# A change to a kernel

A Trainium2 kernel in raw Bass. Each change is traced through the code before it is run; then its result is given, and at the end why.

## The inputs

From the reference program:

~~~python
D_MODEL = 1024
BATCH = 1
SEQ = 512
DEPTH = 2
HEAD_DIM = 64
QBLOCK = 128
N_A = 8
N_B = 8
N_B_KV = 2
WINDOW = 128
N_C = 8
N_IDX = 8
D_IDX = 32
TOPK_MAX = 256
N_D = 8
Q_LORA = 256
KV_LORA = 128
QK_NOPE = 64
QK_ROPE = 32
V_DIM = 64
ROPE_THETA = 10000.0
REL_BUCKETS = 32
REL_MAX_EXACT = 16
REL_MAX_DIST = 128
REL_SLOTS = N_B + N_C
D_FF = 4 * D_MODEL
EPS = 1e-6
EVEN_SIZES = (N_A * HEAD_DIM, N_A * HEAD_DIM, N_A * HEAD_DIM, N_A,
              N_B * HEAD_DIM, N_B_KV * HEAD_DIM, N_B_KV * HEAD_DIM)
EVEN_IN = sum(EVEN_SIZES)
EVEN_OUT = N_A * HEAD_DIM + N_B * HEAD_DIM
ODD_SIZES = (N_C * HEAD_DIM, HEAD_DIM, HEAD_DIM,
             N_IDX * D_IDX, D_IDX, N_IDX,
             Q_LORA, KV_LORA, QK_ROPE)
ODD_IN = sum(ODD_SIZES)
ODD_OUT = N_C * HEAD_DIM + N_D * V_DIM
kernel_name = "hybrid_fox_swa_dsa_mla_trunk"
_drawn_inputs = setup_inputs
def setup_inputs(seed: int = 0) -> dict:
    key = jax.random.key(seed)
    ks = jax.random.split(key, 20)
    NE = (DEPTH + 1) // 2
    NO = DEPTH // 2
    f32 = jnp.float32
    def nrm(k, shape, fan_in):
        return jax.random.normal(k, shape, f32) * (fan_in ** -0.5)
    def gain(k, shape):
        return 1.0 + 0.02 * jax.random.normal(k, shape, f32)
    return {
        "x": jax.random.normal(ks[0], (BATCH, SEQ, D_MODEL), f32),
        "norm_mix_e": gain(ks[1], (NE, D_MODEL)),
        "w_in_e": nrm(ks[2], (NE, D_MODEL, EVEN_IN), D_MODEL),
        "b_forget": 2.0 + 0.5 * jax.random.normal(ks[3], (NE, N_A), f32),
        "sink_logits": 0.5 * jax.random.normal(ks[4], (NE, N_B), f32),
        "w_out_e": nrm(ks[5], (NE, EVEN_OUT, D_MODEL), EVEN_OUT),
        "norm_mix_o": gain(ks[6], (NO, D_MODEL)),
        "w_in_o": nrm(ks[7], (NO, D_MODEL, ODD_IN), D_MODEL),
        "norm_cq": gain(ks[8], (NO, Q_LORA)),
        "norm_ckv": gain(ks[9], (NO, KV_LORA)),
        "w_uq": nrm(ks[10], (NO, Q_LORA, N_D * (QK_NOPE + QK_ROPE)), Q_LORA),
        "w_ukv": nrm(ks[11], (NO, KV_LORA, N_D * (QK_NOPE + V_DIM)), KV_LORA),
        "w_out_o": nrm(ks[12], (NO, ODD_OUT, D_MODEL), ODD_OUT),
        "norm_mlp": gain(ks[13], (DEPTH, D_MODEL)),
        "w_mlp1": nrm(ks[14], (DEPTH, D_MODEL, D_FF), D_MODEL),
        "w_mlp2": nrm(ks[15], (DEPTH, D_FF, D_MODEL), D_FF),
        "rel_bias": 0.5 * jax.random.normal(ks[16], (REL_BUCKETS, REL_SLOTS), f32),
        "norm_final": gain(ks[17], (D_MODEL,)),
    }
def setup_inputs(seed=0):
    import zlib
    import numpy as np
    out = dict(_drawn_inputs(seed))
    spreads = {}
    factors = {'norm_mix_e': 4.436,
     'sink_logits': 8.0,
     'norm_mix_o': 5.97,
     'norm_cq': 8.0,
     'norm_ckv': 8.0,
     'norm_final': 2.868}
    for name, (base, spread) in spreads.items():
        noise = np.random.default_rng([zlib.crc32(name.encode()), seed]).standard_normal(out[name].shape)
        drawn = base * np.exp(spread * noise) if base else spread * noise
        out[name] = __import__('jax').numpy.asarray(drawn.astype(out[name].dtype))
    for name, factor in factors.items():
        out[name] = (out[name] * factor).astype(out[name].dtype)
    return out
~~~

## The kernel

This version passes the check below. Parts that the changes do not touch are left out, as marked.

~~~python
from contextlib import ExitStack
import numpy as np
import concourse.bass as bass
from concourse import mybir
F32 = mybir.dt.float32
F32R = mybir.dt.float32r
BF16 = mybir.dt.bfloat16
ALU = mybir.AluOpType
ACT = mybir.ActivationFunctionType
AX = mybir.AxisListType
P = 128
D = 1024
KT = D // P
S = 512
NQ = S // P
# ... lines 16 to 20 left out
HD = 64
NH = 8
W = 128
N_IDX, D_IDX = 8, 32
# ... lines 25 to 28 left out
ROPE = 32
# ... lines 30 to 32 left out
C_LEN, B_LEN = S + P - 1, 2 * W + P - 1
# ... lines 34 to 67 left out
NORM_TILES = (KT, KT, KT, 2, 1, KT, KT)
SQ_BEFORE = {k: sum(NORM_TILES[1:i]) for i, k in enumerate(NORMS)}
ADD_BEFORE = {k: sum(n - 1 for m, n in zip(NORMS[1:i], NORM_TILES[1:i]) if m != "cq") for i, k in enumerate(NORMS)}
XG_BEFORE = {"mix_e": 0, "mlp0": KT, "mix_o": 2 * KT, "mlp1": 3 * KT, "final": 4 * KT}
def slab_plan():
    def pair(i):
        return [(f"ka{i}", 512 + P * i), (f"qa{i}", P * i), (f"va{i}", 1024 + P * i)]
    even = pair(0)[:1] + [("fa", 1536)] + pair(0)[1:] + pair(1) + pair(2)[:2] + pair(3)[:1] + pair(2)[2:] + pair(3)[1:2] \
        + [("kb", 2056)] + pair(3)[2:] + [("qb0", 1544), ("vb", 2184)] + [(f"qb{i}", 1544 + P * i) for i in range(1, 4)]
    odd = [("nar", 896), ("qi0", 640), ("qi1", 768), ("cq0", 936), ("cq1", 1064), ("ckv", 1192), ("kv", 512)] \
        + [(f"qc{i}", P * i) for i in range(4)]
    return even, odd
EVEN, ODD = slab_plan()
EVEN_AT = {e[0]: n for n, e in enumerate(EVEN)}
FA = EVEN_AT["fa"]
LEAD = 5
SLABS_AT = {-2: (5,), -1: (6, 7), 0: (8,), 1: (9,), 2: (10, 11), 3: (12,), 4: (13, 14), 5: (15,), 6: (16,), 7: (17,), 9: (18,)}
V_INSIDE = (3, 6, 10, 13)
SPARE_STEP = 12
OUT_TILES_AT = {10: ((0, 0, 1),), 11: ((0, 1, 2),), 12: ((0, 2, 3),), 13: ((0, 3, 4),), 14: ((0, 4, 6),), 15: ((1, 0, 3),)}
# ... lines 88 to 94 stand in the diff
N_MLP0 = N_OUT0 + KT
N_IN1 = N_MLP0 + 2 * KT * GROUPS
N_OUT1 = N_IN1 + len(ODD)
N_MLP1 = N_OUT1 + KT
N_END = N_MLP1 + 2 * KT * GROUPS
NAR = N_IN1
W_SPARE1 = N_OUT1 + 2
GAIN = {"mix_e": 0, "mlp0": 8, "mix_o": 16, "mlp1": 24, "final": 32, "cq": 40, "ckv": 42}
N_GAIN = 43
def trunk(nc, x, norm_mix_e, w_in_e, b_forget, sink_logits, w_out_e, norm_mix_o, w_in_o, norm_cq, norm_ckv,
          w_uq, w_ukv, w_out_o, norm_mlp, w_mlp1, w_mlp2, rel_bias, norm_final,
          c_onehot, c_fixed, c_rope, out):
    with ExitStack() as ctx:
        def sb(name, shape, dt=F32):
            return ctx.enter_context(nc.sbuf_tensor(name, shape, dt))
        def sem(name):
            return ctx.enter_context(nc.semaphore(name))
        bank = [ctx.enter_context(nc.psum_tensor(f"bank{i}", [P, 512], F32)) for i in range(8)]
        bias_rows = nc.dram_tensor("bias_rows", (2 * NH, 1024), F32, kind="Internal").ap()
# ... lines 114 to 138 left out
        probs = sb("probs", [P, 2, 1280])
        probT_h = sb("probT_h", [P, 1280], F32R)
        probT_l = sb("probT_l", [P, 1280], F32R)
        score = sb("score", [P, 1152])
# ... lines 143 to 151 left out
        widx = sb("widx", [P, NQ, N_IDX])
        best8 = sb("best8", [P, 3, 8])
        fin = sb("fin", [P, 4, NQ])
        x_sums = sb("x_sums", [P, NQ])
        spare = sb("spare", [P, 1])
        at = [0]
# ... lines 158 to 161 left out
        def tiles(n, w=S):
# ... lines 163 to 165 left out
        def pair_slot():
            return {"q": tiles(2), "q2": tiles(2), "k1": tiles(2), "k2": tiles(2), "v": tiles(NQ, 2 * P)}
        pairs = [pair_slot(), pair_slot()]
        kb = (tiles(2), tiles(2))
        vb = tiles(NQ, 2 * P)
        qb = [tiles(2), tiles(2)]
        at[0] = slots_from
        att_b = (tiles(4), tiles(4))
        w_spare = (take(1024), take(1024))
        at[0] = 0
        hid = (tiles(KT), tiles(KT))
        at[0] += 2048
        xn = (tiles(KT), tiles(KT))
        at[0] = 0
        qd = (tiles(2), tiles(2))
        kd = (tiles(2), tiles(2))
        vd = tiles(NQ, 2 * NH * HD)
        wuq = (tiles(2, 1024), tiles(2, 1024))
        wuk = (take(512), take(512))
        wuv = (take(512), take(512))
        cq = (tiles(2), tiles(2))
        ckv = (take(S), take(S))
        kc = (take(S), take(S))
        vc = tiles(NQ, P)
        w_spare1 = (wuq[0][:, 0, :], wuq[0][:, 1, :])
        qi = (qd[0], qd[1])
# ... lines 192 to 200 stand in the diff
        x_tok = [(praw[:, 0:512], praw[:, 512:1024]), (praw[:, 1024:1536], praw[:, 1536:2048]),
                 (tbuf_flat[:, 0:512], tbuf_flat[:, 512:1024]), (score[:, 0:512], score[:, 512:1024])]
        x_rows = (praw[:, 0:1024], praw[:, 1024:2048], tbuf_flat, score[:, 0:1024])
        otok = praw[:, 0:2048].rearrange("p (a n) -> p a n", a=2)
        qc_raw = [rope[:, :], strip_raw[:, 0, :], strip_raw[:, 1, :], rstd[:, :]]
        diag = [sqsum, sq[:, 1, :]]
        onehot = strip_raw[0:BUCKETS + 1, :, :].rearrange("p a b -> p (a b)")
        bias_out = strip_raw[0:2 * NH, :, :].rearrange("p a b -> p (a b)")
        g_rows = rstd_q[0:N_GAIN, 0:P]
        table = rstd_k[0:BUCKETS + 1, 2 * P:2 * P + 2 * NH]
        w_scaled = rstd_q[0:N_IDX, :]
        kr64 = strip_raw[0:64, 1, :]
        raw_loaded = [sem("raw_loaded0"), sem("raw_loaded1")]
        fixed_loaded = sem("fixed_loaded")
        gains_loaded = sem("gains_loaded")
        setup_loaded = sem("setup_loaded")
        x_loaded = [sem(f"x_loaded{a}") for a in range(NQ)]
        x_turned = sem("x_turned")
        x_copied_a = sem("x_copied_a")
# ... lines 220 to 229 left out
        slab_taken = sem("slab_taken")
# ... lines 231 to 276 left out
        low_lo = sem("low_lo")
        wi_scaled = sem("wi_scaled")
        wi_turned = sem("wi_turned")
        widx_ready = sem("widx_ready")
        idx_ready = sem("idx_ready")
        relu_ready = sem("relu_ready")
        idx_added = sem("idx_added")
# ... lines 284 to 290 left out
        qi_lo = sem("qi_lo")
# ... lines 292 to 324 left out
        def weights_of(n):
            def block(w, col, width=P, row=0, rows=D):
                return w[row:row + rows, col:col + width].rearrange("(k p) n -> p k n", p=P)
# ... lines 328 to 430 left out
        def low_pieces():
# ... lines 432 to 434 left out
            for k in range(2):
                src, dst = columns(uq_raw[:, k, :], 96), [columns(wuq[a][:, k, :], P) for a in range(2)]
                for odd in range(2):
                    r = HD * (1 - odd)
                    for d0, d1, c0 in ((HD * odd, HD * odd + HD, 0), (r, r + 32, 64), (r + 32, r + 48, 80), (r + 48, r + 64, 64)):
                        pieces.append((src[:, odd::2, c0:c0 + d1 - d0], [t[:, odd::2, d0:d1] for t in dst]))
            for w, c in ((wuk, slice(0, HD)), (wuv, slice(HD, P))):
                pieces.append((columns(ukv_raw, P)[:, :, c], [columns(w[a], HD) for a in range(2)]))
            return pieces
        N_LOW = len(low_pieces())
# ... lines 445 to 448 left out
        def _(sp):
            def load_slab(n, src=None):
# ... lines 451 to 453 left out
                if n == NAR:
                    w = w_in_o[0]
                    dst = raw[:, n % 2, :].rearrange("p (k n) -> p k n", k=KT)
                    for c0, c1, d0 in ((896, 960, 0), (1320, 1352, 64), (1336, 1352, 96), (1320, 1336, 112)):
                        sp.dma_start(dst[:, :, d0:d0 + c1 - c0],
                                     w[:, c0:c1].rearrange("(k p) n -> p k n", p=P)).then_inc(raw_loaded[n % 2], 16)
# ... lines 460 to 482 left out
            def load_strip(j):
# ... lines 484 to 486 left out
                if attention(j) == "B":
                    row, off, width, c0 = j % NH, C_LEN, 2 * W, 2
                else:
                    row, off, width, c0 = NH + j % NH, 0, S, 0
                src = bias_rows[row:row + 1, off:off + width + P - 1]
                src = bass.AP(src.tensor, src.offset, [[1, P], [1, width]])
                sp.dma_start(strip_raw[:, slot, c0:c0 + width], src).then_inc(strip_loaded[slot], 16)
            for a in range(NQ):
# ... lines 495 to 530 left out
            for a in range(NQ):
# ... lines 532 to 537 left out
        def _(pe):
            mm = nc.tensor.matmul
            def product(dst, lhs, rhs, start=True, stop=True, check=True):
                mm(dst, lhs[0], rhs[0], start=start, stop=False, skip_group_check=not check)
                mm(dst, lhs[0], rhs[1], start=False, stop=False, skip_group_check=not check)
                return mm(dst, lhs[1], rhs[0], start=False, stop=stop, skip_group_check=not check)
            def slab(n, slot, dst, acts, tile_wait=None, width=P, norm_part=None, after=KT - 1, hooks={}):
                pe.wait_ge(w_hi, n + 1)
                pe.wait_ge(w_lo, n + 1)
                for k in range(KT):
                    if tile_wait:
                        tile_wait(k)
                    cols = slice(width * k, width * (k + 1))
                    last = product(dst, (wh[:, slot, cols], wl[:, slot, cols]), (acts[0][:, k, :], acts[1][:, k, :]),
# ... lines 552 to 558 left out
            def slab_tiles(n, ks, whole, act=lambda a, k: (xh, xl)[a][:, k, :]):
                pe.wait_ge(w_hi, n + 1)
                pe.wait_ge(w_lo, n + 1)
                for k in ks:
                    cols = slice(P * k, P * (k + 1))
                    w = weights(n)
                    last = product(pj(n)[:, :], (w[0][:, cols], w[1][:, cols]), (act(0, k), act(1, k)),
# ... lines 566 to 568 left out
            def sum_squares(norm):
# ... lines 570 to 574 left out
                for a in range(NQ):
                    last = mm(bank[0][:, a:a + 1], sqsum[:, P * a:P * (a + 1)], ones[:, 0:1], start=True, stop=second is None)
                    if second is not None:
                        last = mm(bank[0][:, a:a + 1], second[:, P * a:P * (a + 1)], ones[:, 0:1], start=False, stop=True)
                last.then_inc(sum_ready, 1)
            def spread(norm):
                pe.wait_ge(diag_ready, NORMS.index(norm) + 1)
                mm(bank[0][:, :], ones[:, :], sq[:, 0, :], start=True, stop=True).then_inc(spread_done, 1)
            def turn_values(n, b):
                pe.wait_ge(slab_taken, n + 1)
                for a in range(NQ):
# ... lines 586 to 588 left out
            def mlp_group(n0, H0, norm, g):
                base = n0 + 16 * g
                for s in range(2 * KT):
                    n = base + s
                    pe.wait_ge(slab_taken, n - 3)
# ... lines 594 to 604 left out
            def scores(j):
# ... lines 606 to 624 left out
                for i, (blk, b, col, width, _) in enumerate(units(j)):
# ... lines 626 to 628 left out
                    qs = slice(P * blk, P * (blk + 1))
                    last_in_bank = i + 1 == len(units(j)) or units(j)[i + 1][1] != b
                    if kind == "B":
# ... lines 632 to 634 left out
                        c0 = 0 if width == 258 else 128
                        if c0 == 0:
                            mm(dst, flip_r[:, :], strip_h[:, slot, 0:258], start=True, stop=False)
                            mm(dst, flip_r[:, :], strip_l[:, slot, 0:258], start=False, stop=False)
                        else:
                            mm(dst[:, 0:2], flip_r[:, :], strip_h[:, slot, 0:2], start=True, stop=False)
                            mm(dst[:, 0:2], flip_r[:, :], strip_l[:, slot, 0:2], start=False, stop=True)
                            mm(dst[:, 2:130], flip_r[:, :], strip_h[:, slot, 130:258], start=True, stop=False)
                            mm(dst[:, 2:130], flip_r[:, :], strip_l[:, slot, 130:258], start=False, stop=False)
                        k0 = max(blk - 1, 0) * P
                        ks = slice(k0, k0 + width - 2)
                        qh = qb[t % 2][:, h % 2, qs]
                        mm(dst[:, 2:width], qh, kb[0][:, kv, ks], start=False, stop=False)
                        last = mm(dst[:, 2:width], qh, kb[1][:, kv, ks], start=False, stop=True)
                    else:
                        dst = bank[b][:, col:col + width]
                        if kind == "A":
                            own, e = pairs[(h // 2) % 2], h % 2
                            mm(dst, own["q"][:, e, qs], own["k1"][:, e, 0:width], start=True, stop=False)
                            mm(dst, own["q2"][:, e, qs], own["k2"][:, e, 0:width], start=False, stop=False)
                            last = mm(dst[:, P * blk:P * (blk + 1)], ident_b[:, :], causal[:, :], start=False, stop=True)
                        elif kind == "D":
                            product(dst, (qd[0][:, slot, qs], qd[1][:, slot, qs]),
                                    (kd[0][:, slot, 0:width], kd[1][:, slot, 0:width]), start=True, stop=False)
                            last = mm(dst[:, P * blk:P * (blk + 1)], ident_b[:, :], causal[:, :], start=False, stop=True)
                        else:
                            t = h // 2
                            off = S - width
                            mm(dst, flip_r[:, :], strip_h[:, slot, off:S], start=True, stop=False)
                            mm(dst, flip_r[:, :], strip_l[:, slot, off:S], start=False, stop=False)
                            if blk:
                                c0, w = SC[blk]
                                mm(dst, ident_b[:, :], mask_c[:, c0:c0 + w], start=False, stop=False)
                            q = (xh, xl)[h % 2][:, t, qs]
                            mm(dst, q, kc[0][:, 0:width], start=False, stop=False)
                            last = mm(dst, q, kc[1][:, 0:width], start=False, stop=True)
# ... lines 671 to 678 left out
            def turn_probs(j, parts_of=lambda kind: range(4)):
                slot = j % 2
                if j == 0:
                    pe.wait_ge(slab_taken, 3)
                if j == 2 * NH:
                    pe.wait_ge(slab_taken, N_OUT1)
# ... lines 685 to 690 left out
                for i in parts_of(attention(j)):
# ... lines 692 to 694 left out
                    for q in range(q0, q0 + nq, P):
# ... lines 696 to 702 left out
                        if j >= 2 * NH:
                            done = mm(dst, probs[:, slot, c:c + P], diag[slot][:, q:q + P], start=True, stop=True)
                        else:
                            done = nc.tensor.transpose(dst, probs[:, slot, c:c + P], ident[:, :])
                    if i + 1 == len(parts) or parts[i + 1][1] != b:
                        done.then_inc(pt_ready, 1)
            def values_of(j, dst, stationary, check=True):
                for i, (kt, b, col, q0, nq) in enumerate(pt_parts(j)):
# ... lines 711 to 713 left out
                    mm(out_q, stationary(kt), probT_h[:, pc:pc + nq], start=i == 0, stop=False, skip_group_check=not check)
                    last = mm(out_q, stationary(kt), probT_l[:, pc:pc + nq], start=False, stop=i == 3,
                              skip_group_check=not check)
                last.then_inc(o_ready, 1)
            def values(j):
                h = j % NH
                if attention(j) == "D":
# ... lines 721 to 723 left out
                    for i, (kt, b, col, q0, nq) in enumerate(pt_parts(j)):
# ... lines 725 to 727 left out
                        last = product(dst[:, q0:q0 + nq], (vd[:, kt, c:c + HD], vd[:, kt, c + HD:c + P]),
# ... lines 729 to 745 left out
            def latent_query(h):
                if h == 0:
                    pe.wait_ge(p_lo, SPLIT0 + 4)
                    pe.wait_ge(low_lo, N_LOW)
                else:
                    pe.wait_ge(dq_taken, h)
                if h == 2:
                    pe.wait_ge(slab_taken, N_IN1 + 8)
                if h >= 3 and h % 2:
                    pe.wait_ge(dk_taken, (h + 1) // 2)
                for k in range(2):
                    last = product(query_bank(h)[:, :],
# ... lines 758 to 760 left out
            def latent_keys(t):
# ... lines 762 to 765 left out
                product(key_bank(t)[:, :], (wuk[0][:, P * t:P * (t + 1)], wuk[1][:, P * t:P * (t + 1)]),
# ... lines 767 to 779 left out
            def first_slab(n, norm_part=None, after=KT - 1):
                if n >= 4:
                    pe.wait_ge(slab_taken, n - 1 if n >= 6 else n - 3)
                if n >= 6 and is_v(n - 2):
                    pe.wait_ge(p_lo, placed(n - 2))
                rows = HD if n == FA else P
                slab(n, n % 2, pj(n)[0:rows, :], (xh, xl), (lambda k: pe.wait_ge(xg_lo, k + 1)) if n == 0 else None,
                     width=rows, norm_part=norm_part, after=after)
            def turn_own(n):
                pe.wait_ge(slab_taken, n + 1)
                for a in range(NQ):
                    last = nc.tensor.transpose(pj(n)[:, P * a:P * (a + 1)], tbuf[:, n % 2, P * a:P * (a + 1)], ident[:, :])
                last.then_inc(vt_ready, 1)
            def first_out_tiles(i, k0, k1):
                if i < 2:
                    pe.wait_ge(slab_taken, N_OUT0 - 1 + i)
# ... lines 796 to 829 left out
            def out_projection(n0, last):
# ... lines 831 to 838 left out
                for n in range(n0 + 2, n0 + KT):
                    if n >= n0 + 4:
                        pe.wait_ge(slab_taken, n - 3)
# ... lines 842 to 844 left out
            for a in range(NQ):
# ... lines 846 to 855 left out
            def bias_products():
                pe.wait_ge(setup_loaded, 16 * N_SETUP)
                for c in range(2):
                    last = mm(bank[1 + c][0:2 * NH, :], table, onehot[:, 512 * c:512 * (c + 1)], start=True, stop=True)
# ... lines 860 to 868 left out
                first_step(s)
            first_out_tiles(0, KT - 1, KT)
            first_out_tiles(1, KT - 1, KT)
            first_out_tiles(2, 1, KT)
            for n in range(N_OUT0 + 3, N_OUT0 + KT):
                if n >= N_OUT0 + 4:
                    pe.wait_ge(slab_taken, n - 3)
                else:
                    pe.wait_ge(o_sum, 2 * NH)
                slab_tiles(n, range(KT), range(KT), att)
            mlp(N_MLP0, 0, "mlp0")
            def input_slab(i, hooks={}):
                n = N_IN1 + i
                pe.wait_ge(slab_taken, n - 3)
                slab(n, n % 2, pj(n)[:, :], (xh, xl), (lambda k: pe.wait_ge(xg_lo, 2 * KT + k + 1)) if i == 0 else None,
                     hooks=hooks)
            input_slab(0, {4: lambda: sum_squares("mix_o")})
            input_slab(1, {3: lambda: spread("mix_o")})
            input_slab(2)
            pe.wait_ge(slab_taken, N_IN1)
            slab_tiles(N_IN1 + 3, range(2), range(KT))
            pe.wait_ge(wi_scaled, 1)
            for a in range(NQ):
# ... lines 892 to 913 stand in the diff
            slab_tiles(N_IN1 + 5, range(2, KT), range(KT))
            def latent_values(a):
                if a == 0:
                    pe.wait_ge(p_lo, SPLIT0 + 3)
                    pe.wait_ge(low_lo, N_LOW)
                if a >= 2:
# ... lines 920 to 926 stand in the diff
            def first_latents():
                heads(2 * NH, 4 * NH, steps1[:1])
            input_slab(6, {2: lambda: sum_squares("cq")})
            input_slab(7, {1: lambda: spread("cq"), 6: cq_read})
            pe.wait_ge(widx_ready, 1)
            turn_values(N_IN1 + 6, 3)
            input_slab(8, {1: lambda: spread("ckv"), 6: first_latents})
            latent_values(0)
            latent_values(1)
            input_slab(9, {4: lambda: heads(2 * NH, 4 * NH, steps1[1:2])})
            latent_values(2)
            latent_values(3)
            input_slab(10, {4: lambda: heads(2 * NH, 4 * NH, steps1[2:3])})
            heads(2 * NH, 4 * NH, steps1[3:-1])
            out_projection(N_OUT1, 32)
            mlp(N_MLP1, KT * GROUPS, "mlp1")
            pe.wait_ge(slab_taken, N_END)
            sum_squares("final")
            pe.wait_ge(xg_hi, XG_BEFORE["final"] + KT)
            for a in range(NQ):
# ... lines 947 to 955 left out
        def _(act):
            def copy(dst, src, scale=1.0):
                return nc.scalar.activation(dst, src, ACT.Copy, scale=scale)
# ... lines 959 to 967 left out
            def split_slab(n):
                if n < N_END:
                    split(n % 2, raw_count(n), n - 1 if n >= 2 else None)
# ... lines 971 to 992 left out
            def projected(p, name, n, parts=range(2)):
                t = tbuf[:, n % 2, :]
                if name[0] == "v":
# ... lines 996 to 1000 left out
                    b = pj(n)[:, :].rearrange("p (a e c) -> p a e c", a=NQ, e=2)
                    copy(v_halves(v_tile(name))[0], b).then_inc(p_hi, 1)
                    return
                act.wait_ge(slab_taken, n + 1)
                if name[0:2] in ("ka", "qa"):
# ... lines 1006 to 1013 left out
                    else:
                        for e in parts:
                            rows = slice(HD * e, HD * (e + 1))
                            copy(own["q"][rows, e, :], t[rows, :])
                            last = copy(own["q2"][HD:P, e, :], t[rows, :])
                    if 1 in parts:
                        last.then_inc(p_hi, 1)
                elif name[0:2] == "qb":
# ... lines 1022 to 1024 left out
                    for e in parts:
                        rows = slice(HD * e, HD * (e + 1))
                        last = copy(qb[i % 2][rows, e, :], t[rows, :])
# ... lines 1028 to 1035 left out
                elif name == "nar":
                    copy(ki[0][0:32, :], t[0:32, :]).then_inc(p_hi, 1)
                    copy(w_scaled, t[32:32 + N_IDX, :], float(N_IDX ** -0.5)).then_inc(wi_scaled, 1)
                    for r in range(32, P, 32):
                        copy(ki[0][r:r + 32, :], t[0:32, :])
                elif name == "kv":
# ... lines 1042 to 1044 left out
                    b = bank[3][:, :].rearrange("p (a c) -> p a c", a=NQ)
# ... lines 1046 to 1052 left out
                else:
                    i = int(name[2])
                    copy(qi[0][:, i, :], t).then_inc(p_hi, 1)
# ... lines 1056 to 1064 left out
            def mlp_group(n0, H0, g, norm=None, low=False):
                for s in range(2 * KT):
# ... lines 1067 to 1072 left out
                    elif norm:
                        m = s - KT
                        square(norm, m, xT[:, m, :], (slab_taken, n + 1))
# ... lines 1076 to 1100 left out
            def probs_hi(s, parts=range(3)):
                for k, (b, c0, w) in enumerate(pt_banks(s)):
# ... lines 1103 to 1107 left out
                    copy(probT_h[:, 512 * k:512 * k + w], bank[b][:, c0:c0 + w]).then_inc(pt_hi, 1)
            def exponentials(j):
# ... lines 1110 to 1113 left out
                for i, (blk, b, col, w, pc) in enumerate(us):
                    act.wait_ge(max_ready, 3 * j + b + 1)
                    e = nc.scalar.activation(probs[:, slot, pc:pc + w], bank[b][:, col:col + w], ACT.Exp,
# ... lines 1117 to 1138 left out
            def late_query(i):
                act.wait_ge(slab_taken, N_OUT1)
                copy(xh[0:HD, i, :], qc_raw[i][0:HD, :])
                copy(xl[HD:P, i, :], qc_raw[i][HD:P, :]).then_inc(late_hi, 1)
            def latent_key_hi(h):
# ... lines 1144 to 1147 left out
                rows = slice(HD * e, HD * (e + 1))
                copy(kd[0][rows, e, :], tbuf[rows, 1, :]).then_inc(dk_hi, 1)
# ... lines 1150 to 1153 left out
            def first_step(s):
# ... lines 1155 to 1168 left out
                for n in slabs_of(s):
                    split_slab(n + 2)
# ... lines 1171 to 1196 left out
            def out_projection(n0, norm):
                for m in range(KT):
                    n = n0 + m
                    act.wait_ge(slab_done, n + 1)
                    if m > 2:
                        split_slab(n + 2)
                    elif m == 1:
                        split_slab(n0 + 3)
                        split(n0 % 2, raw_count(n0 + 4), n0 + 1)
                    square(norm, m, xT[:, m, :], (slab_taken, n + 1))
# ... lines 1207 to 1212 left out
            for key, src in (("mix_e", norm_mix_e[0]), ("mlp0", norm_mlp[0]), ("mix_o", norm_mix_o[0]),
                             ("mlp1", norm_mlp[1]), ("final", norm_final), ("cq", norm_cq[0]), ("ckv", norm_ckv[0])):
                rows = src.shape[0] // P
                act.dma_start(g_rows[GAIN[key]:GAIN[key] + rows, :], src.rearrange("(t p) -> t p", p=P))\
# ... lines 1217 to 1223 left out
            split_slab(0)
# ... lines 1225 to 1229 left out
            for m in range(KT):
                if m in (0, 4):
                    act.wait_ge(x_copied_v, 2 * NQ - 1 + m // 4)
# ... lines 1233 to 1238 left out
            split_slab(2)
# ... lines 1240 to 1245 left out
            split_slab(3)
# ... lines 1247 to 1249 left out
            split_slab(4)
# ... lines 1251 to 1253 left out
            split_slab(5)
            act.wait_ge(bias_made, 1)
            for c in range(2):
                last = copy(bias_out[:, 512 * c:512 * (c + 1)], bank[1 + c][0:2 * NH, :])
            last.then_inc(bias_copied, 1)
            projected(2, EVEN[3][0], 3)
            split_slab(6)
            projected(3, EVEN[4][0], 4)
            for s in FIRST_STEPS:
                first_step(s)
            output_half(2 * NH - 1)
            output_hi(2 * NH - 1)
            out_projection(N_OUT0, "mlp0")
            mlp(N_MLP0, 0, "mlp0", "mix_o", low=True)
            p0 = SPLIT0
            root("mix_o")
            split_slab(N_IN1 + 2)
            projected(p0, "nar", N_IN1)
            split_slab(N_IN1 + 3)
            projected(p0 + 1, "qi0", N_IN1 + 1)
            act.wait_ge(ki_lo, 1)
            for r in range(32, P, 32):
# ... lines 1276 to 1294 stand in the diff
            act.wait_ge(kr_rotated, 2)
            copy(kr[0][1], kr64)
            copy(kr[0][0], kr64).then_inc(kr_hi, 1)
            act.wait_ge(kr_lo, 1)
            copy(kr[1][0], f32(kr[1][1])).then_inc(kr_ready, 1)
            def latent_values_hi(a):
                act.wait_ge(diag_ready, NORMS.index("ckv") + 1)
                act.wait_ge(dv_ready, a + 1)
                copy(v_halves(vd)[0][:, a], bank[1 + a % 2][:, :].rearrange("p (h c) -> p h c", h=NH),
                     fin[:, 3, a:a + 1]).then_inc(dv_hi, 1)
            steps = head_steps(2 * NH, 4 * NH)
            projected(p0 + 5, "ckv", N_IN1 + 5)
            split_slab(N_IN1 + 7)
            root("cq")
            split_slab(N_IN1 + 8)
            act.wait_ge(norm_ready, NORMS.index("cq") + 1)
            copy(rstd_odd[0:HD, :], rstd_q[HD:P, :])
            copy(rstd_odd[HD:P, :], rstd_q[0:HD, :]).then_inc(odd_ready, 1)
            root("ckv")
            load_exp()
            projected(p0 + 6, "kv", N_IN1 + 6)
            split_slab(N_IN1 + 9)
            heads(2 * NH, 4 * NH, steps[:1])
            split_slab(N_IN1 + 10)
# ... lines 1319 to 1323 left out
            split_slab(N_OUT1)
# ... lines 1325 to 1327 left out
            split_slab(N_OUT1 + 1)
# ... lines 1329 to 1335 left out
            for a in range(NQ):
# ... lines 1337 to 1341 left out
        def _(pool):
# ... lines 1343 to 1355 left out
            def low(m):
                for i, (src, dst) in enumerate(low_pieces()[m::KT]):
                    pool.wait_ge(low_hi, low_before(m) + i + 1)
                    sub(dst[1], src, dst[0].bitcast(F32)).then_inc(low_lo, 1)
            def prepare(j):
                slot, h = j % 2, j % NH
                if attention(j) == "A":
# ... lines 1363 to 1366 left out
                    nc.gpsimd.tensor_scalar(pairs[(h // 2) % 2]["q2"][0:64, h % 2, :], rstd_q[0:64, :], gate[:, 2 + h:3 + h],
                                            gate[:, 2 + NH + h:3 + NH + h], ALU.mult, ALU.add).then_inc(prep_ready, 1)
# ... lines 1369 to 1400 left out
            def diagonal(j):
# ... lines 1402 to 1404 left out
                nc.gpsimd.tensor_tensor(diag[j % 2].rearrange("p (a c) -> p a c", a=NQ),
                                        ident.unsqueeze(1).to_broadcast([P, NQ, P]),
                                        rsum[:, j % 2, :].unsqueeze(2).to_broadcast([P, NQ, P]),
                                        ALU.mult).then_inc(diag_made, 1)
# ... lines 1409 to 1419 left out
            def split_key(h):
# ... lines 1421 to 1426 left out
                rows = slice(HD * e, HD * (e + 1))
                sub(kd[1][rows, e, :], tbuf[rows, 1, :], kd[0][rows, e, :].bitcast(F32)).then_inc(dk_lo, 1)
# ... lines 1429 to 1434 left out
            def cut_future():
                pool.wait_ge(score_clear, 1)
                for blk in (1, 2, 3):
                    c0 = SC[blk][0] + P * blk
                    last = nc.gpsimd.affine_select(out=score[:, c0:c0 + P], in_=score[:, c0:c0 + P], compare_op=ALU.is_ge,
                                                   fill=NEG, base=0, pattern=[[-1, P]], channel_multiplier=1)
                last.then_inc(causal_cut, 1)
            def split_key_index():
                pool.wait_ge(p_hi, SPLIT0 + 1)
                sub(ki[1][0:32, :], tbuf[0:32, N_IN1 % 2, :], ki[0][0:32, :].bitcast(F32)).then_inc(ki_lo, 1)
            def split_query_index(i):
                pool.wait_ge(p_hi, SPLIT0 + i + 2)
                sub(qi[1][:, i, :], tbuf[:, (N_IN1 + i + 1) % 2, :], qi[0][:, i, :].bitcast(F32)).then_inc(qi_lo, 1)
# ... lines 1448 to 1497 left out
        def _(dve):
# ... lines 1499 to 1504 left out
            def mean_squares(norm, sums):
                width = {"cq": Q_LORA, "ckv": KV_LORA}.get(norm, D)
                dve.wait_ge(sum_ready, NORMS.index(norm) + 1)
                own.link(v.tensor_scalar(fin[:, 0, :], sums, 1.0 / width, EPS, ALU.mult, ALU.add))
                v.reciprocal(fin[:, 1, :], fin[:, 0, :]).then_inc(rec_ready, 1)
            def refined_root(norm):
                ms, b, y = fin[:, 0, :], fin[:, 1, :], fin[:, 2, :]
                dve.wait_ge(root_ready, NORMS.index(norm) + 1)
                own.link(v.scalar_tensor_tensor(b, y, -0.5, y, ALU.mult, ALU.mult))
                own.link(v.tensor_tensor(b, b, ms, ALU.mult))
                own.link(v.scalar_tensor_tensor(fin[:, 3, :], b, 1.5, y, ALU.add, ALU.mult))
            def token_factors(norm):
                mean_squares(norm, bank[0][:, 0:NQ])
                refined_root(norm)
            def diagonal(norm):
                for a in range(NQ):
                    last = v.tensor_scalar(sq[:, 0, P * a:P * (a + 1)], ident, fin[:, 3, a:a + 1], None, ALU.mult)
# ... lines 1522 to 1525 left out
            def take_factors(norm, dst, factor=None):
# ... lines 1527 to 1529 left out
                else:
                    last = v.tensor_tensor(dst, bank[0][:, :], factor, ALU.mult)
# ... lines 1532 to 1536 left out
            def take_slab(n, scale=1.0, dst=None):
                dve.wait_ge(slab_done, n + 1)
                if n in (N_IN1 + 2, N_IN1 + 3, N_IN1 + 4) and dst is None:
# ... lines 1540 to 1543 left out
                    else:
                        dve.wait_ge(qi_lo, n - N_IN1 - 2)
# ... lines 1546 to 1549 left out
                v.scalar_tensor_tensor(tbuf[:, n % 2, :] if dst is None else dst, pj(n)[:, :], scale, rstd[:, :], ALU.mult, ALU.mult)\
                    .then_inc(slab_taken, 1)
            def add_squares(norm, m):
# ... lines 1553 to 1555 left out
                v.tensor_tensor(sqsum[:, :], sqsum[:, :], sq[:, m % 2, :], ALU.add).then_inc(sq_added, 1)
            def normed_lo(norm, m):
# ... lines 1558 to 1560 left out
                v.scalar_tensor_tensor(lo, xT[:, m, :], gain[:, GAIN[norm] + m:GAIN[norm] + m + 1],
                                       f(hi), ALU.mult, ALU.subtract).then_inc(xg_lo, 1)
            def projected(p, name, n):
                t = tbuf[:, n % 2, :]
                if name == "fa":
                    dve.wait_ge(gate_hi, 1)
                    own.link(sub(rstd_q[32:64, :], rstd_q[32:64, :], pairs[0]["k2"][32:64, 0, :]))
                    for own_pair in pairs:
                        for e in range(2):
                            last = v.tensor_scalar(own_pair["k2"][0:64, e, :], rstd_q[0:64, :], gate[:, 0:1], gate[:, 1:2],
                                                   ALU.mult, ALU.add)
# ... lines 1572 to 1574 left out
                if name[0] == "v":
                    hi, lo = v_halves(v_tile(name))
                    last = sub(lo, pj(n)[:, :].rearrange("p (a e c) -> p a e c", a=NQ, e=2), hi)
                elif name[0:2] == "ka":
                    own_pair = pairs[int(name[2]) % 2]
                    for e in range(2):
                        rows = slice(HD * e, HD * (e + 1))
                        last = sub(own_pair["k2"][HD:P, e, :], t[rows, :], own_pair["k1"][rows, e, :])
                elif name[0:2] in ("qa", "qb"):
                    i = int(name[2])
                    to = pairs[i % 2]["q"] if name[1] == "a" else qb[i % 2]
                    for e in range(2):
                        rows, other = slice(HD * e, HD * (e + 1)), slice(HD * (1 - e), HD * (2 - e))
                        last = sub(to[other, e, :], t[rows, :], to[rows, e, :])
                elif name == "kb":
                    for kv in range(2):
                        rows = slice(HD * kv, HD * (kv + 1))
                        for d in range(2):
                            last = sub(kb[1][HD * d:HD * (d + 1), kv, :], t[rows, :], kb[0][rows, kv, :])
                elif name == "kv":
                    b = bank[3][:, :].rearrange("p (a c) -> p a c", a=NQ)
                    last = sub(vc[:, :, HD:P], b[:, :, HD:P], vc[:, :, 0:HD])
                elif name[0:2] == "cq" or name == "ckv":
# ... lines 1598 to 1601 left out
                    last = v.scalar_tensor_tensor(lo, t, gain[:, g:g + 1], f(hi), ALU.mult, ALU.subtract)
                last.then_inc(p_lo, 1)
            t0, t1 = probs[0:64, 1, 0:512], probs[0:64, 1, 512:1024]
            s0, s1, q0 = sq[0:64, 0, :], sq[0:64, 1, :], rstd_q[0:64, :]
            def gate_taken():
                dve.wait_ge(slab_done, FA + 1)
                dve.wait_ge(setup_loaded, 16 * N_SETUP)
                own.link(v.tensor_tensor(t0, pj(FA)[0:64, :], rstd[0:64, :], ALU.mult))
                v.tensor_scalar(t0, t0, bfor[0:64, :], None, ALU.add).then_inc(slab_taken, 1)
                dve.wait_ge(slab_taken, FA + 1)
                v.scalar_tensor_tensor(s0, t0, -1.0, t0, ALU.mult, ALU.min).then_inc(fg_in, 1)
            def gate_after_exp():
                dve.wait_ge(fg_out, 1)
                own.link(v.tensor_scalar(s0, s1, 1.0, None, ALU.add))
                own.link(v.scalar_tensor_tensor(t1, s0, -1.0, s1, ALU.add, ALU.subtract))
                v.tensor_scalar(q0, s0, -0.5, 1.5, ALU.mult, ALU.add).then_inc(fg_in, 1)
            def gate_after_log():
# ... lines 1619 to 1621 left out
                own.link(v.tensor_tensor(t1, t1, q0, ALU.mult))
                own.link(v.tensor_tensor(s1, s1, t1, ALU.subtract))
                own.link(v.scalar_tensor_tensor(t0, t0, 0.0, s1, ALU.min, ALU.subtract))
                v.tensor_tensor_scan(q0, s0, t0, 0.0, ALU.mult, ALU.add).then_inc(fg_in, 1)
                dve.wait_ge(fg_in, 3)
            def mlp_group(n0, H0, g, norm=None):
                for s in range(2 * KT):
# ... lines 1629 to 1631 left out
                    if s < KT:
                        H = 8 * g + (H0 + s)
                        t, h = tbuf[:, s % 2, :], sq[:, s % 2, :]
                        v.tensor_tensor(t, ps, rstd[:, :], ALU.mult).then_inc(slab_taken, 1)
                        dve.wait_ge(slab_taken, n + 1)
                        if s >= 2:
                            dve.wait_ge(h_lo, H - 1)
                        v.scalar_tensor_tensor(h, t, 0.0, t, ALU.max, ALU.mult).then_inc(h32, 1)
                        dve.wait_ge(h_hi, H + 1)
                        sub(hid[1][:, s, :], h, hid[0][:, s, :]).then_inc(h_lo, 1)
                    else:
                        m = s - KT
                        v.tensor_tensor(xT[:, m, :], ps, xT[:, m, :], ALU.add).then_inc(slab_taken, 1)
# ... lines 1645 to 1654 left out
            def out_projection(n0, norm):
                for m in range(KT):
                    dve.wait_ge(slab_done, n0 + m + 1)
                    v.tensor_tensor(xT[:, m, :], pj(n0 + m)[:, :], xT[:, m, :], ALU.add).then_inc(slab_taken, 1)
# ... lines 1659 to 1661 left out
            def maxima(j):
# ... lines 1663 to 1665 left out
                for i, (blk, b, col, w, _) in enumerate(us):
# ... lines 1667 to 1677 left out
            def normalise(j):
                sums(j)
                dve.wait_ge(rsum_ready, j + 1)
                for blk, _, _, w, pc in units(j):
                    pr = probs[:, j % 2, pc:pc + w]
                    v.tensor_scalar(pr, pr, rsum[:, j % 2, blk:blk + 1], None, ALU.mult).then_inc(probs_ready, 1)
            def probs_lo(s, parts=range(3)):
                for k, (b, c0, w) in enumerate(pt_banks(s)):
# ... lines 1686 to 1688 left out
                    c = slice(512 * k, 512 * k + w)
                    sub(probT_l[:, c], bank[b][:, c0:c0 + w], probT_h[:, c]).then_inc(pt_lo, 1)
            def outputs_summed(s):
# ... lines 1692 to 1694 left out
                v.tensor_tensor(o, out_bank(s)[HD:P, :], o, ALU.add).then_inc(o_sum, 1)
# ... lines 1696 to 1723 left out
            def heads(first, last, steps):
                for s in steps:
# ... lines 1726 to 1739 left out
                    if s - FIRST_ROUND_STEP == ROUNDS - EARLY_ROUNDS - 1:
                        v.tensor_scalar(mask_c[:, :], score[:, :], 0.5 * TAKEN, NEG, ALU.is_gt, ALU.mult)\
                            .then_inc(mask_ready, 1)
            def take_latent_query(h):
                scale = float((HD + ROPE) ** -0.5)
# ... lines 1745 to 1750 left out
                v.scalar_tensor_tensor(tbuf[:, 0, :], query_bank(h)[:, :], scale, factor, ALU.mult, ALU.mult)\
                    .then_inc(dq_taken, 1)
            def take_latent_keys(t):
# ... lines 1754 to 1758 left out
                v.tensor_tensor(tbuf[:, 1, :], key_bank(t)[:, :], rstd_k[:, :], ALU.mult).then_inc(dk_taken, 1)
            def top8():
                for blk in (1, 2, 3):
                    c0, w = SC[blk]
                    last = v.max(best8[:, blk - 1, :], score[:, c0:c0 + w])
                own.link(last)
                for blk in (1, 2, 3):
                    c0, w = SC[blk]
                    last = v.match_replace(score[:, c0:c0 + w], best8[:, blk - 1, :], score[:, c0:c0 + w], TAKEN)
                own.link(last)
            def rotate(t):
                a, b = sq[64:96, 0, :], sq[64:96, 1, :]
                v.tensor_tensor(a, t[64:96, :], rope[64:96, :], ALU.mult)
                own.link(v.tensor_tensor(b, t[96:128, :], rope[96:128, :], ALU.mult))
                for r in (0, ROPE):
                    v.tensor_tensor(kr64[r:r + ROPE, :], a, b, ALU.add).then_inc(kr_rotated, 1)
# ... lines 1775 to 1781 left out
            dve.wait_ge(x_copied_v, 2 * NQ)
# ... lines 1783 to 1796 left out
            take_slab(2, HD ** -0.5)
            gate_after_log()
            projected(1, EVEN[2][0], 2)
            projected(None, "fa", FA)
            take_slab(3)
            projected(2, EVEN[3][0], 3)
            take_slab(4)
            projected(3, EVEN[4][0], 4)
            for s in FIRST_STEPS:
                first_step(s)
            outputs_summed(2 * NH - 1)
            last_output_lo()
            out_projection(N_OUT0, "mlp0")
            mlp(N_MLP0, 0, "mlp0", "mix_o")
            p0 = SPLIT0
            v.memset(score[:, :], 0.0).then_inc(score_clear, 1)
            rsqrt("mix_o", rstd[:, :])
            take_slab(N_IN1)
            dve.wait_ge(slab_taken, N_IN1 + 1)
            rotate(tbuf[:, N_IN1 % 2, :])
            take_slab(N_IN1 + 1)
            take_slab(N_IN1 + 2)
            dve.wait_ge(wi_turned, 1)
            v.tensor_copy(widx[:, :, :].rearrange("p a b -> p (a b)"), bank[3][:, 0:NQ * N_IDX]).then_inc(widx_ready, 1)
# ... lines 1821 to 1839 stand in the diff
                v.scalar_tensor_tensor(lo[:, a], bank[1 + a % 2][:, :].rearrange("p (h c) -> p h c", h=NH), fin[:, 3, a:a + 1],
                                       f(hi[:, a]), ALU.mult, ALU.subtract).then_inc(dv_lo, 1)
            steps = head_steps(2 * NH, 4 * NH)
            take_slab(N_IN1 + 4)
            top8()
            projected(p0 + 4, "cq1", N_IN1 + 4)
            top8()
            take_slab(N_IN1 + 5)
            projected(p0 + 5, "ckv", N_IN1 + 5)
            spread_factors("cq")
            top8()
            take_slab(N_IN1 + 6)
            take_factors("cq", rstd_q[:, :], rope[:, :])
            top8()
            top8()
            spread_factors("ckv")
            take_slab(N_IN1 + 7, HD ** -0.5, qc_raw[0])
            projected(p0 + 6, "kv", N_IN1 + 6)
            top8()
            take_factors("ckv", rstd_k[:, :])
# ... lines 1860 to 1878 left out
            for a in range(NQ):
# ... lines 1880 to 1882 left out
                v.tensor_scalar(otok[:, a % 2, 0:512], bank[1 + (2 * a) % 6][:, :], fin[:, 3, a:a + 1], None, ALU.mult)\
# ... lines 1884 to 1900 left out
~~~

## The check

Each version is built for the chip and then run in the instruction-level simulator with its race detector on. The run must end, and the outputs must be finite and agree with the reference within bounds. A version can fail by a data race, a semaphore race, a deadlock, NaN or inf, wrong values, a read of memory that it has not written, or a refusal by the build. The simulator fills memory that was never written with NaN and refuses most reads of bytes that still belong to an earlier tile.

## Change 1, to the kernel above

~~~diff
--- before.py
+++ after.py
@@ -88,7 +88,8 @@
 LAST_OUT_TILES = ((1, 3, 7), (0, 6, 7), (2, 0, 1))
 W_SPARE = 21
 SPARE_STEP1 = 28
-IDX_TILES = tuple(((3 + (2 + 2 * i) // 8, (2 + 2 * i) % 8), (3 + (3 + 2 * i) // 8, (3 + 2 * i) % 8)) for i in range(N_IDX))
+IDX_GROUPS = tuple((g, blk) for g in range(2) for blk in (1, 2, 3))
+IDX_TILES = tuple(tuple((3 + i // 8, i % 8) for i in range(3 * n + 2, min(3 * n + 5, 18))) for n in range(len(IDX_GROUPS)))
 N_IN0 = 0
 N_OUT0 = N_IN0 + len(EVEN)
 SPLIT0 = len(EVEN) - 1
@@ -192,9 +193,9 @@
         ki = (kd[0][:, 0, :], kd[1][:, 0, :])
         kr = [[kd[a][HD * (1 - e):HD * (2 - e), e, :] for e in range(2)] for a in range(2)]
         rstd_odd = mask_c[:, 0:2 * S].bitcast(F32)
-        relu = probs[:, 1, 0:1152]
         SC = {1: (0, 256), 2: (256, 384), 3: (640, 512)}
         praw = probs[:, :, :].rearrange("p a b -> p (a b)")
+        relu = praw[:, 0:2048].rearrange("p (a n) -> p a n", a=4)
         uq_raw = praw[:, 0:1536].rearrange("p (k n) -> p k n", k=2)
         ukv_raw = praw[:, 1536:2560]
         tbuf_flat = tbuf[:, :, :].rearrange("p a b -> p (a b)")
@@ -892,22 +893,23 @@
                 last = nc.tensor.transpose(bank[3][:, 8 * a:8 * a + 8], w_scaled[:, P * a:P * (a + 1)],
                                            ident[0:8, 0:8])
             last.then_inc(wi_turned, 1)
-            for i in range(N_IDX):
-                r = 32 * (i % 4)
-                if i == 0:
+            for n, (g, blk) in enumerate(IDX_GROUPS):
+                if n == 0:
                     pe.wait_ge(ki_lo, 1)
-                if i == 1:
                     pe.wait_ge(ki_spread, 1)
-                if i % 4 == 0:
-                    pe.wait_ge(qi_lo, i // 4 + 1)
-                for blk in (1, 2, 3):
-                    if i:
-                        pe.wait_ge(relu_ready, 3 * (i - 1) + blk)
-                    w = SC[blk][1]
-                    qs = slice(P * blk, P * (blk + 1))
-                    product(bank[blk - 1][:, 0:w], (qi[0][r:r + 32, i // 4, qs], qi[1][r:r + 32, i // 4, qs]),
-                            (ki[0][r:r + 32, 0:w], ki[1][r:r + 32, 0:w])).then_inc(idx_ready, 1)
-                for m, k in IDX_TILES[i]:
+                else:
+                    pe.wait_ge(relu_ready, 4 * n)
+                if blk == 1:
+                    pe.wait_ge(qi_lo, g + 1)
+                w = SC[blk][1]
+                qs = slice(P * blk, P * (blk + 1))
+                for a, b in ((0, 0), (0, 1), (1, 0)):
+                    for i in range(4):
+                        rows = slice(32 * i, 32 * (i + 1))
+                        last = mm(bank[i][:, 0:w], qi[a][rows, g, qs], ki[b][rows, 0:w], start=(a, b) == (0, 0), stop=a == 1)
+                        if a == 1:
+                            last.then_inc(idx_ready, 1)
+                for m, k in IDX_TILES[n]:
                     if k == 0:
                         pe.wait_ge(slab_taken, N_IN1 + m - 3)
                     slab_tiles(N_IN1 + m, [k], range(KT))
@@ -920,7 +922,7 @@
                     pe.wait_ge(dv_lo, a - 1)
                 ts = slice(P * a, P * (a + 1))
                 product(bank[1 + a % 2][:, :], (ckv[0][:, ts], ckv[1][:, ts]), wuv).then_inc(dv_ready, 1)
-            pe.wait_ge(relu_ready, 3 * N_IDX)
+            pe.wait_ge(relu_ready, 4 * len(IDX_GROUPS))
             def cq_read():
                 pe.wait_ge(norm_ready, NORMS.index("cq") + 1)
                 sum_squares("ckv")
@@ -1276,19 +1278,19 @@
                 last = copy(ki[1][r:r + 32, :], f32(ki[1][0:32, :]))
             last.then_inc(ki_spread, 1)
             projected(p0 + 2, "qi1", N_IN1 + 2)
-            for i in range(N_IDX):
-                for blk in (1, 2, 3):
-                    c0, w = SC[blk]
-                    act.wait_ge(idx_ready, 3 * i + blk)
-                    if i:
-                        act.wait_ge(idx_added, 3 * (i - 1) + blk)
-                    else:
-                        act.wait_ge(low_lo, N_LOW)
-                    nc.scalar.activation(relu[:, c0:c0 + w], bank[blk - 1][:, 0:w], ACT.Relu,
-                                         scale=float(D_IDX ** -0.5)).then_inc(relu_ready, 1)
-                if i in (1, 5):
-                    split_slab(N_IN1 + 4 + i // 4)
-                if i == 4:
+            for n in range(4 * len(IDX_GROUPS)):
+                g, blk = IDX_GROUPS[n // 4]
+                w = SC[blk][1]
+                act.wait_ge(idx_ready, n + 1)
+                if n >= 4:
+                    act.wait_ge(idx_added, n - 3)
+                else:
+                    act.wait_ge(low_lo, N_LOW)
+                nc.scalar.activation(relu[:, n % 4, 0:w], bank[n % 4][:, 0:w], ACT.Relu,
+                                     scale=float(D_IDX ** -0.5)).then_inc(relu_ready, 1)
+                if n in (5, 15):
+                    split_slab(N_IN1 + 4 + n // 8)
+                if n == 13:
                     projected(p0 + 3, "cq0", N_IN1 + 3)
             split_slab(N_IN1 + 6)
             projected(p0 + 4, "cq1", N_IN1 + 4)
@@ -1821,19 +1823,20 @@
             dve.wait_ge(widx_ready, 1)
             dve.wait_ge(low_lo, N_LOW)
             dve.wait_ge(causal_cut, 1)
-            for i in range(N_IDX):
-                if i == 4:
+            for n in range(4 * len(IDX_GROUPS)):
+                g, blk = IDX_GROUPS[n // 4]
+                if n == 12:
                     take_slab(N_IN1 + 3)
-                if i == 6:
+                if n == 18:
                     projected(p0 + 3, "cq0", N_IN1 + 3)
-                for blk in (1, 2, 3):
-                    c0, w = SC[blk]
-                    dve.wait_ge(relu_ready, 3 * i + blk)
-                    if i:
-                        dve.wait_ge(idx_added, 3 * (i - 1) + blk)
-                    v.scalar_tensor_tensor(score[:, c0:c0 + w], relu[:, c0:c0 + w], widx[:, blk, i:i + 1],
-                                           score[:, c0:c0 + w], ALU.mult, ALU.add).then_inc(idx_added, 1)
-            dve.wait_ge(idx_added, 3 * N_IDX)
+                c0, w = SC[blk]
+                i = 4 * g + n % 4
+                dve.wait_ge(relu_ready, n + 1)
+                if n % 4:
+                    dve.wait_ge(idx_added, n)
+                v.scalar_tensor_tensor(score[:, c0:c0 + w], relu[:, n % 4, 0:w], widx[:, blk, i:i + 1],
+                                       score[:, c0:c0 + w], ALU.mult, ALU.add).then_inc(idx_added, 1)
+            dve.wait_ge(idx_added, 4 * len(IDX_GROUPS))
             def latent_values_lo(a):
                 dve.wait_ge(dv_hi, a + 1)
                 hi, lo = v_halves(vd)
~~~

### Trace

1. Hunks in order.
- Constants: `IDX_GROUPS` is six (g, blk) pairs. `IDX_TILES` has one entry per group, starting at tile 3n+2 and capped at 18.
- Buffers: `relu` moves from `probs[:, 1, 0:1152]` to `praw[:, 0:2048]`, four slots of 512.
- PE: each group runs four 32-row tiles into `bank[0]` to `bank[3]`, with `idx_ready` +4 and a wait on `relu_ready` 4n.
- PE: the closing wait becomes `relu_ready` 24.
- ACT: 24 relus, slot and bank n % 4, with splits at n = 5 and 15 and cq0 at n = 13.
- DVE: 24 adds into `score`, with `take_slab(N_IN1 + 3)` at 12 and cq0 at 18.

2. Tile schedule. Group 0 gives i = 2, 3, 4 → (3,2), (3,3), (3,4). Group 2 gives 8, 9, 10 → (4,0), (4,1), (4,2). Group 4 gives 14, 15, 16 → (4,6), (4,7), (5,0). Group 5 gives only 17 → (5,1). The old table also ran 2 to 17, so `slab_tiles(N_IN1 + 5, range(2, KT), ...)` still continues correctly.

3. Can the splits lag and hang the PE? Tile (4,0) in group 2 needs `w_hi` for slab N_IN1+4. ACT splits it after relu 5, which needs `idx_ready` 6 (groups 0 and 1 give 8) and `idx_added` 2. Tile (5,0) in group 4 needs the split after relu 15, which needs `idx_ready` 16 from groups 0 to 3. `split_slab(N_IN1 + 5)` waits for slab N_IN1+3 to be done, and its k = 7 tile is i = 7, in group 1. The index expression 4 + n // 8 gives 4 at n = 5 and 5 at n = 15. No cycle appears.

4. cq0. DVE takes slab N_IN1+3 before add 12, after adds 0 to 11. ACT wants it after relu 13, which needs `idx_added` 10. DVE projects cq0 before add 18, after ACT's copy at 13, and ACT's copy does not wait on DVE's projection. The `slab_taken` waits at (4,0) and (5,0) are N_IN1+1 and N_IN1+2, both reached before the loops. This makes progress.

5. Relu slots and banks 0 to 2. ACT relu 4 waits `idx_added` 1, so add 0 has read slot 0. Relu 23 waits 20, so add 19 has read slot 3. PE group 1 waits `relu_ready` 4, so all four banks have been read; group 5 waits 20. `idx_ready` is incremented by the last matmul of each bank in the order 0, 1, 2, 3, and the Trainium skill's TensorE page says MATMULs complete in program order. ACT's n+1 count therefore identifies its bank.

6. Row tiles and accumulation. Row tile i writes only `bank[i]`, at most 512 columns. The three passes are (0,0) with start, (0,1), then (1,0) with stop. No two row tiles share a bank, so the page's row-tile collision does not arise. `ki_spread` is now awaited before the first group, and `qi_lo` g+1 before the first group of each g, so the operands on all four row groups exist.

7. New relu bytes. `praw[:, 0:2048]` covers `uq_raw` and part of `ukv_raw`. ACT waits `low_lo` N_LOW for n = 0 to 3, before the first write of each slot. Later, exponentials for head 16 write probs slot 0, which formerly did not hold relu. They wait on `max_ready`, which DVE raises in the heads phase, after its own `dve.wait_ge(idx_added, 4 * len(IDX_GROUPS))`. That closes the reuse.

8. Score dependence on DVE. At n % 4 == 0 there is no direct wait. Add 12 reads the blk 1 region last written by add 3. It waits `relu_ready` 13, whose relu 12 waited for `idx_added` 9, so add 3 is complete. Adds 4 and 8 touch fresh regions covered by `causal_cut`. Within a group, `idx_added` n orders each pair. Ordered.

9. Bank 3 is new to this phase. Who used it just before? The PE transposes `w_scaled` into `bank[3][:, 8 * a:8 * a + 8]` and raises `wi_turned`. DVE then does `dve.wait_ge(wi_turned, 1)` and `v.tensor_copy(widx..., bank[3][:, 0:NQ * N_IDX])`, raising `widx_ready`. The question is whether the first write of group 0, tile 3, into `bank[3][:, 0:256]` waits for that read.

10. Waits between `wi_turned` and that matmul: `ki_lo` 1, `ki_spread` 1, `qi_lo` 1. There is no `relu_ready` wait at n = 0. `ki_lo` comes from Pool's `split_key_index`, waiting on `p_hi` SPLIT0+1. `ki_spread` comes from ACT's copies after `ki_lo`, printed before `projected(..., "qi1", ...)`. `qi_lo` 1 comes from `split_query_index(0)`, waiting on `p_hi` SPLIT0+2. These descend from DVE's takes of slabs N_IN1 and N_IN1+1, and DVE issues the widx copy after `take_slab(N_IN1 + 2)`. None of the printed sources follows the copy.

11. Does a later wait help? `pe.wait_ge(widx_ready, 1)` stands before `turn_values(N_IN1 + 6, 3)`, long after all groups. DVE's own `widx_ready` wait guards its adds, not the PE. The old loop's index products wrote only `bank[blk - 1]`, banks 0 to 2, so they needed no such order. The same bytes, columns 0 to 31, are now read by DVE and overwritten by PE with only `wi_turned` before both. The skill's PSUM page names a TensorE write beside a VectorE read of one bank and quadrant as a collision. Even a near miss in time leaves the pair unordered. Pool's instruction order is left out, but its printed helpers wait on nothing derived from `widx_ready`.

12. Bank 0 by comparison: it held the mix_o factors, read by DVE before `take_slab(N_IN1)`, and `qi_lo` 1 descends from the following slab's take. That one is ordered. After the loop, `pe.wait_ge(relu_ready, 24)` frees all four banks before `sum_squares` and bank 3's next transposes.

13. Weighing: the counts, relu slots and progress hold. The one fault is group 0's write to `bank[3]` against DVE's widx read, unordered on every schedule and met at the first index group. Wrong widx values could follow, but the conflict comes first. The forecast is a data race on PSUM bank 3.

Verdict before the run: it fails with a data race (chance of passing: 4 in 100).

### Result

The version failed with a data race.

~~~text
PsumBankConflict: PSUM bank conflict (core 0): PE WRITE(bank3) and the earlier PE WRITE(bank3) both use PSUM bank 3, partitions 0-31, and nothing orders them: the earlier instruction is PE instruction #2836 and engine PE is only synchronized with PE instructions through #2802. PSUM collision: two Tensor Engine matmuls from different row tiles (stationary operands at SBUF partitions 0 and 96, tiling mode 32x128) write the same PSUM bank quadrant (partitions 0-127 and 0-127) without ordering. The PE array runs different row tiles of one tiling mode concurrently; on trn2 this is NRT error 1004 (PSUM_COLLISION) at 4 or more fp32 columns per matmul and silently wrong sums at 1-2 columns.
Prior Instruction I-3234 :  PE Matmult out=[dt.float32@bank3_set+24:[[512, 128], [1, 8]]] in=[dt.float32@fixed_set:[[146, 8], [1, 8]], dt.float32@rstd_q_set+384:[[512, 8], [1, 128]]] start_tensor_calc=True stop_tensor_calc=True is_transpose=True tile_size=(32, 128) tile_position=(0, 0)  update:S[wi_turned]++1
Current Instruction I-3241 :  PE Matmult out=[dt.float32@bank3_set:[[512, 128], [1, 256]]] in=[dt.float32r@ur_set+1869824:[[19456, 32], [1, 256]], dt.float32r@ur_set+1867904:[[19456, 32], [1, 128]]] start_tensor_calc=True stop_tensor_calc=False tile_size=(32, 128) tile_position=(96, 0) 
~~~

## Trying a fix

Steps 9 to 11 found the missing wait, but the message names another pair: the last `w_scaled` transpose, I-3234, PE #2836, and group 0's first matmul into `bank[3]`, I-3241. Eight rows put the transpose on row tile (0, 0); `rows` 96 to 127 put the matmul on (96, 0). Queue order does not separate row tiles, and PE is synchronized only through #2802, since `ki_lo`, `ki_spread` and `qi_lo` do not follow the transposes. The line `last = mm(bank[i][:, 0:w], ...)` set it off by reaching bank 3. A repair must order that write after the transposes and after DVE's `widx` copy. `widx_ready` covers both, because the copy waits for `wi_turned`; waiting for `wi_turned` alone would leave the copy unordered. No other bank holds these transposes.

~~~diff
--- before.py
+++ after.py
@@ -898,4 +898,5 @@
                     pe.wait_ge(ki_lo, 1)
                     pe.wait_ge(ki_spread, 1)
+                    pe.wait_ge(widx_ready, 1)
                 else:
                     pe.wait_ge(relu_ready, 4 * n)
~~~

The wait orders bank 3's first index write after DVE's copy and, through `wi_turned`, after all four transposes. PE has issued input slab 2 and the transposes by then, so DVE can reach the copy without an index product, and no deadlock is expected. Later groups keep row tile i on bank i behind `relu_ready`. The remaining risk is a second conflict in left-out lines or in the new relu bytes, which looks small. Chance of passing: 88 in 100.

The patched version passed the check.

The passing run confirms that `pe.wait_ge(widx_ready, 1)` removes the reported conflict and that no deadlock or second fault follows; the patched version was not run on a chip. The patch cures the fault and keeps the whole change. It also holds back group 0's writes to banks 0 to 2, although only the write to bank 3 needs the wait. "A repair must order that write" is too strong: transposes and copy in a bank outside 0 to 3 would also avoid this pair.

## Why change 1 failed

The deciding rule is stated by the message and by the Trainium skill's PSUM page: different row tiles of one tiling mode may not write one bank quadrant at once, and queue order does not prevent it. Before the change the index products wrote only `bank[blk - 1]`, banks 0 to 2.

A chip is exposed too: the page reports a measured error 1004 for such overlaps at 4 or more columns. This kernel on a chip: not run.

The trace in hindsight. Steps 9 to 11 found the right bank, transposes and missing order, but named another pair: DVE's `widx` read against PE's write. The reported pair is PE against PE.

Step 6 is false for the bank as a whole: "No two row tiles share a bank". `bank[3]` gets row tile 0 from the transposes and row tile 3 from i = 3. Step 11 is false in "with only `wi_turned` before both": PE never waits on `wi_turned`, so that semaphore does not order the transposes' completion before the i = 3 write. Step 13 is false in "The one fault": there are two conflicts, both from the same missing wait. The message names only the first, but it implies the second: DVE's copy waits for `wi_turned`, so a write ordered after the copy would also have been ordered after the transposes.

Step 10 rested on Pool's left-out order; "only synchronized with PE instructions through #2802" confirms that those waits do not cover the transposes. The passing run supports the progress and slot counts of steps 2 to 5, 7 and 8.

To carry over. When a change spreads row-tiled matmuls over more PSUM banks, check each new bank's previous PE write as well as its previous reader: a transpose whose input spans few partitions, as the eight rows here, runs on a row tile itself.
